# A change to a kernel

A Trainium2 kernel in raw Bass. Each change is traced through the code before it is run; then its result is given, and at the end why.

## The inputs

From the reference program:

~~~python
D_MODEL = 1024
BATCH = 1
SEQ = 512
DEPTH = 2
N_META = 16
BLOCK = 128
N_FRONT = BLOCK - N_META
ROPE_THETA = 500000.0
ROT_FRAC_DIV = 4
EPS = 1e-6
NEG_INF = -1e30
D_FF = 2816
DIFF_HEADS = 4
DIFF_HEAD_DIM = 64
DIFF_V_DIM = 2 * DIFF_HEAD_DIM
DIFF_EPS = 1e-5
MLA_HEADS = 4
MLA_NOPE = 128
MLA_ROPE = 64
MLA_V = 128
MLA_Q_RANK = 256
MLA_KV_RANK = 256
SWA_HEADS = 16
SWA_KV_HEADS = 2
SWA_GROUP = SWA_HEADS // SWA_KV_HEADS
SWA_HEAD_DIM = 64
WINDOW = 128
N_EVEN = (DEPTH + 1) // 2
N_ODD = DEPTH // 2
DIFF_QK_COLS = DIFF_HEADS * 2 * DIFF_HEAD_DIM
DIFF_V_COLS = DIFF_HEADS * DIFF_V_DIM
AB_SPLITS = (DIFF_QK_COLS,
             2 * DIFF_QK_COLS,
             2 * DIFF_QK_COLS + DIFF_V_COLS,
             2 * DIFF_QK_COLS + DIFF_V_COLS + MLA_Q_RANK,
             2 * DIFF_QK_COLS + DIFF_V_COLS + MLA_Q_RANK + MLA_KV_RANK)
AB_IN_COLS = AB_SPLITS[-1] + MLA_ROPE
AB_OUT_COLS = DIFF_V_COLS + MLA_HEADS * MLA_V
SWA_Q_COLS = SWA_HEADS * SWA_HEAD_DIM
~~~

The reference program's inputs, by name, type and shape:

~~~text
x: float32 [1, 512, 1024]
meta_tokens: float32 [16, 1024]
ffn1_norm: float32 [2, 1024]
ffn1_w_gate: float32 [2, 1024, 2816]
ffn1_w_up: float32 [2, 1024, 2816]
ffn1_w_down: float32 [2, 2816, 1024]
mix_norm: float32 [2, 1024]
ab_w_in: float32 [1, 1024, 2112]
diff_lambda_q1: float32 [1, 64]
diff_lambda_k1: float32 [1, 64]
diff_lambda_q2: float32 [1, 64]
diff_lambda_k2: float32 [1, 64]
diff_subln: float32 [1, 128]
mla_q_norm: float32 [1, 256]
mla_w_uq: float32 [1, 256, 768]
mla_kv_norm: float32 [1, 256]
mla_w_ukv: float32 [1, 256, 1024]
ab_w_out: float32 [1, 1024, 1024]
swa_w_qkv: float32 [1, 1024, 1280]
swa_b_qkv: float32 [1, 1280]
swa_sinks: float32 [1, 16]
swa_w_out: float32 [1, 1024, 1024]
swa_b_out: float32 [1, 1024]
ffn2_norm: float32 [2, 1024]
ffn2_w_gate: float32 [2, 1024, 2816]
ffn2_w_up: float32 [2, 1024, 2816]
ffn2_w_down: float32 [2, 2816, 1024]
final_norm: float32 [1024]
~~~

## The kernel

This version passes the check below. Parts that the changes do not touch are left out, as marked.

~~~python
from contextlib import ExitStack
import numpy as np
import concourse.bass as bass
from concourse import mybir
F32 = mybir.dt.float32
F32R = mybir.dt.float32r
BF16 = mybir.dt.bfloat16
ACT = mybir.ActivationFunctionType
ALU = mybir.AluOpType
AX = mybir.AxisListType
P = 128
D = 1024
KD = D // P
META = 16
SEQ = 512
T = META + SEQ
HALF_T = T // 2
F = 2816
FH = F // P // 2
EPS = 1e-6
DIFF_EPS = 1e-5
LAMBDA_INIT = 0.8 - 0.6 * 1.0
DH, DV = 4, 128
MH = 4
MLA_ITEMS = 5 * MH
SH, SD = 16, 64
# ... lines 27 to 32 stand in the diff
NORMS = 7
C_QN, C_KVN, C_SUBLN = NORMS * KD, NORMS * KD + 2, NORMS * KD + 4
C_BQKV = C_SUBLN + 1
C_BOUT = C_BQKV + 10
N_PARAMS = C_BOUT + KD
N_ROW = 4 * 64 + SH
class Span:
    def __init__(self, first):
# ... lines 41 to 44 left out
        else:
            self.width, self.chunks = SEQ, [(0, first)]
            self.stat_starts = [first + P * s for s in range(SEQ // P)]
    def ps(self, pair):
        return pair[:, 0:len(self.chunks), 0:self.width]
    def sb(self, row):
        return row[:, self.first:T].rearrange("p (c n) -> p c n", c=len(self.chunks))
    def ps_at(self, pair, token, n):
        bank = (token - self.first) // self.width
        col = (token - self.first) % self.width
        return pair[:, bank, col:col + n]
ALL = Span(0)
OUT = Span(META)
class Tile:
    def __init__(self, kind, dst, index=0, k=KD, src="x", bias=None):
        self.kind, self.dst, self.index = kind, dst, index
        self.k, self.src, self.bias = k, src, bias
        self.jobs = []
        self.beats = None
        self.aux_ahead = False
    def slot(self):
        return self.o % 2 if self.beats is None or self.aux_ahead else 0
class Item:
    def __init__(self, kind, i, hd, g, p):
        self.kind, self.i, self.hd, self.g, self.p = kind, i, hd, g, p
        self.scale = (192 if kind == "mla" else 64) ** -0.5
# ... lines 71 to 75 left out
            self.blocks = [(0, j, TILE_START[j], j) for j in range(i + 1)]
            per = 4
        self.turns = [self.blocks[j:j + per] for j in range(0, len(self.blocks), per)]
        self.width = META + P * i if i else P
        self.chunks = ([(0, 0, self.width)] if self.width <= 512 else
                       [(c, c * HALF_T, HALF_T) for c in range(2)])
# ... lines 82 to 91 stand in the diff
    for n, unit in enumerate(units[9:]):
# ... lines 93 to 99 stand in the diff
    units += [[Tile("rope_p", "sq", i, bias=2 + i)] for i in range(8)]
    for n, unit in enumerate(units[2:]):
        unit[0].beats = [(), (False, False)] if n == 0 else [(4, 6) if n == 1 else (2, 5), (True, True)]
    units[2][0].aux_ahead = True
    return units
def attention_items(which):
    items = []
    if which == "ab":
        for kind, g0 in (("mla", 0), ("diff", 5)):
# ... lines 109 to 113 left out
def beats_of(items):
    beats = [{} for _ in range(len(items) + 6)]
    for it in items:
# ... lines 117 to 121 left out
        if it.last:
# ... lines 123 to 134 left out
def plan():
# ... lines 136 to 138 left out
    def units(kind, ks, tiles_each, **more):
        st = dict(kind=kind, u0=len(unit_k), o0=at["o"], **more)
# ... lines 141 to 146 left out
    def stats(span, sq):
# ... lines 148 to 151 left out
    def splits_h(st):
        at["norm"] += 1
        st.update(last=True, norm=at["norm"], sq0=at["sq"])
        at["sq"] += KD
    def ffn(n, span):
        at["gated"] = 2 * FH * (n + 1)
        for half in range(2):
            first = half == 0
            units("gu", [KD] * 2 * FH, [1] * 2 * FH, w0=(2 * n + half) * 2 * FH, f0=(2 * n + half) * FH,
                  norm=at["norm"], span=span, stats=stats(span, at["sq"]) if first else None)
            st = units("dn", [FH] * KD, [1] * KD, k=FH, span=span, scale=0.5, weights="dn",
                       w0=(2 * n + half) * KD, act_lo=(2 * n + half + 1) * FH, last=False)
        splits_h(st)
    def projections(which, its_units):
        st = units("proj", [sum(t.k for t in ts) for ts in its_units], [len(ts) for ts in its_units],
                   which=which, units=its_units,
                   pool_from=5 if which == "ab" else 2, norm=at["norm"], act_lo=at["gated"], stats=stats(ALL, at["sq"]))
# ... lines 169 to 220 left out
                it.after = tiles["mv", 3], tiles["mqr", 1], tiles["mv", 3]
# ... lines 222 to 227 left out
        st.update(flat=flat, items=items, beats=beats_of(items), groups=att["g"])
    def out_projection(weights, span, bias):
        st = units("dn", [KD] * KD, [1] * KD, k=KD, span=span, scale=1.0, bias=bias,
                   weights=weights, w0=0, act_lo=None, o_lo=att["g"])
# ... lines 232 to 235 left out
        dn.update(early={c: [k for a, b in blocks for k in a], 1 - c: [k for a, b in blocks for k in b]},
                  early_o_lo=proj["groups"] - (5 if proj["which"] == "ab" else 1))
# ... lines 238 to 253 left out
    stages.append(dict(kind="final", stats=stats(OUT, at["sq"])))
    return stages, unit_k, unit_last
def build(nc, x_t, w_gu, w_dn, w_ab, w_uq, w_ukv, w_abo, w_swa, w_swo, params, row, consts,
# ... lines 257 to 261 left out
    with ctx:
# ... lines 263 to 269 left out
        ROW = T * 4
# ... lines 271 to 284 left out
        rbc = place("rbc", [P, T], F32)
        con = place("con", [P, 3 * P + 2], F32)
        mask_bf = place("mask_bf", [P, 3 * P], BF16)
        par = place("par", [P, N_PARAMS], F32)
# ... lines 289 to 321 left out
        final = place("final", [P, KD, T], F32, at_att + 4 * ROW)
        att = [place(f"att{i}", [P, T], F32, at_att + i * ROW) for i in range(19)]
        mqn, mqr, mkn = att[9:13], att[13:15], att[15:19]
# ... lines 325 to 329 left out
        mv = place("mv", [P, 5, 512], F32, at_att + 19 * ROW + 10240)
# ... lines 331 to 337 left out
        dest = {"dq": dq, "dk": dk, "kr": kr, "mqn": mqn, "mqr": mqr, "mkn": mkn, "dv": dv,
                "mv": mv, "sq": sq, "sk": sk, "sv": sv}
# ... lines 340 to 344 left out
        rbcs = {"x": rbc, "cq": rbc_q, "ckv": rbc_kv}
        dest["craw"] = [craw[:, i, :] for i in range(4)]
# ... lines 347 to 352 left out
        tiles_ps = [ctx.enter_context(nc.psum_tensor(f"tile{i}", [P, 2, 512], F32)) for i in range(2)]
        aux_ps = [ctx.enter_context(nc.psum_tensor(f"aux{i}", [P, 2, 512], F32)) for i in range(2)]
        scores_ps = [tiles_ps[1], aux_ps[0]]
        turn_ps, value_ps = aux_ps[1][:, 0, :], aux_ps[1][:, 1, :]
# ... lines 357 to 359 left out
        def sem(name):
            return ctx.enter_context(nc.semaphore(name))
# ... lines 362 to 367 left out
        tile_out = sem("tile_out")
        aux_full = sem("aux_full")
        aux_out = sem("aux_out")
# ... lines 371 to 396 left out
        sink_exp = sem("sink_exp")
        o_squared = sem("o_squared")
        o_mean = sem("o_mean")
        o_rstd_ready = sem("o_rstd_ready")
        o_taken = sem("o_taken")
        o_ready = sem("o_ready")
# ... lines 403 to 409 stand in the diff
        def landed_count(u):
            return 16 * (u // 2 + 1)
        block = ctx.enter_context(nc.Block())
        @block.sync
        def _(sp):
            sp.dma_start(raw[:, 0, 0:KD * P], w_gu[0, :, :]).then_inc(landed[0], 16)
            sp.dma_start(par[:, :], params).then_inc(params_in, 16)
            for part in range(4):
                ks = slice(part * KD // 4, (part + 1) * KD // 4)
                sp.dma_start(h[:, ks, :], x_t[:, ks, :]).then_inc(h_in[part], 16)
            sp.dma_start(raw[:, 1, 0:KD * P], w_gu[1, :, :]).then_inc(landed[1], 16)
            sp.dma_start(con[:, :], consts).then_inc(consts_in, 16)
            sp.dma_start(mask_bf[:, :], masks).then_inc(consts_in, 16)
            sp.dma_start(lambdas[:, :], row[0:256].partition_broadcast(P)).then_inc(consts_in, 16)
            sp.dma_start(sinks[:, :], row[256:N_ROW].partition_broadcast(P)).then_inc(consts_in, 16)
            sp.dma_start(tab[:, :, :], tables).then_inc(tables_in, 16)
            sources = {"dn": w_dn, "abo": w_abo, "swo": w_swo}
            def load_pairs(src, w0, u0, k, first, last):
                with sp.Fori(first, last) as i:
                    for c in range(2):
                        sp.wait_ge(lo_ready, i * 2 + (u0 + c - 1))
                        sp.dma_start(raw[:, (u0 + c) % 2, 0:k * P],
                                     src[bass.ds(i * 2 + (w0 + c), 1), :, :].rearrange("a p n -> (a p) n")
                                     ).then_inc(landed[(u0 + c) % 2], 16)
            def swap(t):
                sp.wait_ge(tile_out, t.o + 1)
                if t.rope > 1:
                    sp.wait_ge(rope_done, t.rope - 1)
                for start in (0, 64):
                    for to, frm in ((0, 8), (8, 0)):
                        sp.dma_start(swapped[start + to:start + to + 8, :], pre[start + frm:start + frm + 8, :]
                                     ).then_inc(swap_in, 16)
            for st in stages:
                if st["kind"] == "gu":
                    load_pairs(w_gu, st["w0"], st["u0"], KD, 0 if st["u0"] else 1, FH)
                elif st["kind"] == "dn":
                    load_pairs(sources[st["weights"]], st["w0"], st["u0"], st["k"],
                               0 if st["act_lo"] else 2, KD // 2)
                elif st["kind"] == "proj":
# ... lines 449 to 456 left out
                    for n, its_tiles in enumerate(st["units"] + [None]):
                        while loaded < min(n + 4, len(loads)):
                            u = u0 + loaded
                            sp.wait_ge(lo_ready, u - 1)
                            sp.dma_start(raw[:, u % 2, 0:unit_k[u] * P], loads[loaded]).then_inc(landed[u % 2], 16)
                            loaded += 1
# ... lines 463 to 470 stand in the diff
        def _(pe):
            def product(pair, span, blk, slot, x_hi, x_lo, start, stop):
                wh = w_hi[:, slot, blk * P:(blk + 1) * P]
                wl = w_lo[:, slot, blk * P:(blk + 1) * P]
                for n, (w, x) in enumerate(((wh, x_hi), (wh, x_lo), (wl, x_hi))):
                    for bank, t0 in span.chunks:
# ... lines 477 to 479 left out
            def stats_columns(a, span, sq_done):
                pe.wait_ge(summed, sq_done)
                if a >= 2:
                    pe.wait_ge(aux_out, a - 1)
                for j, t0 in enumerate(span.stat_starts):
                    mm = pe.matmul(aux_ps[a % 2][:, 0, j:j + 1], square_sum[:, t0:t0 + P], one_col,
                                   start=True, stop=True)
                mm.then_inc(aux_full, 1)
            def stats_spread(a, span, r):
                pe.wait_ge(rstd_ready, r + 1)
                if a >= 2:
                    pe.wait_ge(aux_out, a - 1)
                for j, t0 in enumerate(span.stat_starts):
                    mm = pe.matmul(span.ps_at(aux_ps[a % 2], t0, P),
                                   rstd[:, j:j + 1].to_broadcast([P, P]), ident, start=True, stop=True)
                mm.then_inc(aux_full, 1)
            def gate_up(st):
                u0, o0, span, norm, s = st["u0"], st["o0"], st["span"], st["norm"], st["stats"]
                first = 0
                if s:
                    for c in range(2):
                        pe.wait_ge(lo_ready, u0 + c + 1)
                        if o0 + c >= 2:
                            pe.wait_ge(tile_out, o0 + c - 1)
                        for k in range(KD):
                            if c == 0:
                                pe.wait_ge(xg_lo_ready, KD * norm + k + 1)
                            mm = product(tiles_ps[(o0 + c) % 2], span, k, (u0 + c) % 2,
# ... lines 508 to 516 left out
                with pe.Fori(first, FH) as f:
                    for c in range(2):
                        pe.wait_ge(lo_ready, f * 2 + (u0 + c + 1))
                        pe.wait_ge(tile_out, f * 2 + (o0 + c - 1))
                        for k in range(KD):
                            mm = product(tiles_ps[(o0 + c) % 2], span, k, (u0 + c) % 2,
                                         xg_hi[:, k, :], xg_lo[:, k, :], k == 0, k == KD - 1)
                        mm.then_inc(tile_full, 1)
            def down(st):
                u0, o0, span, nk = st["u0"], st["o0"], st["span"], st["k"]
                if st["act_lo"]:
                    pe.wait_ge(act_lo_ready, st["act_lo"] - 1)
                else:
                    pe.wait_ge(o_lo, st["o_lo"])
                    for c in range(2):
                        rest = [k for k in range(nk) if k not in st["early"][c]]
                        for k in rest:
                            mm = product(tiles_ps[(o0 + c) % 2], span, k, (u0 + c) % 2,
                                         act_hi[:, k, :], act_lo[:, k, :], False, k == rest[-1])
                        mm.then_inc(tile_full, 1)
                with pe.Fori(0 if st["act_lo"] else 1, KD // 2) as i:
                    for c in range(2):
                        pe.wait_ge(lo_ready, i * 2 + (u0 + c + 1))
                        pe.wait_ge(tile_out, i * 2 + (o0 + c - 1))
# ... lines 541 to 546 left out
            def early_blocks(proj, blocks):
                st = proj["out"]
                for c, k in blocks:
                    if k == st["early"][c][0]:
                        pe.wait_ge(lo_ready, st["u0"] + c + 1)
                        pe.wait_ge(o_lo, st["early_o_lo"])
                        if (st["o0"] + c) % 2 == 0:
                            pe.wait_ge(tile_out, st["o0"])
                            if proj["flat"][-1].jobs:
                                pe.wait_ge(aux_out, proj["flat"][-1].jobs[-1][1] + 1)
                        else:
                            pe.wait_ge(exp_done, proj["last_set"] + 1)
                    product(tiles_ps[(st["o0"] + c) % 2], st["span"], k, (st["u0"] + c) % 2,
                            act_hi[:, k, :], act_lo[:, k, :], k == st["early"][c][0], False)
            def auxiliary(jobs, pair=None):
                for what, a, of in jobs:
                    if what == "columns":
                        stats_columns(a, ALL, of)
                    elif what == "spread":
                        stats_spread(a, ALL, of)
                    else:
                        if of.bias is None:
                            pe.wait_ge(tile_out, of.o + 1)
                        else:
                            pe.wait_ge(biased, of.biased)
                        pe.wait_ge(aux_out, a - 1)
                        to = pair or aux_ps[a % 2]
                        if what == "rotate":
                            rot = rot_m if of.kind == "rope_m" else rot_p
                            for bank, t0 in ALL.chunks:
                                mm = pe.matmul(to[:, bank, 0:HALF_T], rot, pre[:, t0:t0 + HALF_T],
                                               start=True, stop=True)
                        else:
                            for j in range(1, 5):
                                pe.transpose(to[:, 0, (j - 1) * P:j * P],
                                             pre[:, TILE_START[j]:TILE_START[j] + P], ident)
                            mm = pe.transpose(to[:, 1, 0:P], pre[:, 0:P], ident)
                        mm.then_inc(aux_full, 1)
            def scores(it):
                q0 = TILE_START[it.i]
                if it.after:
                    plain, rope, value = it.after
                    if plain:
                        pe.wait_ge(tile_out, plain.o + 1)
                        pe.wait_ge(aux_out, plain.jobs[0][1] + 1)
                    pe.wait_ge(rope_done, rope.rope)
                    pe.wait_ge(aux_out, value.jobs[0][1] + 1)
                    if it.kind == "swa":
                        pe.wait_ge(windows_ready, 1)
                for c, (x, pair, before) in enumerate(it.sets):
# ... lines 597 to 607 left out
                    else:
                        for bank, k0, kn in it.chunks:
                            diagonal = k0 + kn == it.width
                            cols = slot[:, bank, 0:kn]
# ... lines 612 to 624 left out
            def turn_probabilities(it, part):
# ... lines 626 to 632 left out
                for place_in_bank, (kv, _, col, _) in enumerate(it.turns[part]):
                    if it.kind == "swa":
                        src = e_win[:, it.m % 2, kv, col:col + P]
                    elif it.kind == "diff":
                        src = mix[:, it.m % 2, col:col + P]
                    else:
                        src = e_buf[it.m % 2][:, col:col + P]
# ... lines 640 to 685 left out
            def projections(st):
                s, beats = st["stats"], iter(st["beats"])
                n = 0
                for at, its_tiles in enumerate(st["units"]):
# ... lines 690 to 692 left out
                    for t in its_tiles:
                        before = st["flat"][n - 1] if n else None
                        pe.wait_ge(tile_out, t.o if before and before.slot() == t.slot() else t.o - 1)
                        if before and before.beats is not None and before.jobs and not before.aux_ahead:
                            pe.wait_ge(aux_out, before.jobs[-1][1] + 1)
# ... lines 698 to 722 left out
                        if t.beats:
                            if t.beats[1][0]:
                                beat(next(beats))
                            if not t.aux_ahead:
                                auxiliary(t.jobs, tiles_ps[0])
# ... lines 728 to 734 left out
            for st in stages:
                if st["kind"] == "gu":
                    gate_up(st)
                elif st["kind"] == "dn":
                    down(st)
                elif st["kind"] == "proj":
                    projections(st)
                else:
                    s = st["stats"]
                    stats_columns(s["a"], OUT, s["sq"])
                    stats_spread(s["a"] + 1, OUT, s["r"])
        @block.scalar
        def _(act):
            def split_hi(u, k, i=0):
# ... lines 749 to 751 left out
                act.activation(w_hi[:, u % 2, 0:k * P], raw[:, u % 2, 0:k * P], ACT.Copy
                               ).then_inc(hi_ready, 1)
            def residual_hi(norm, d, span):
                row = h[:, bass.ds(d, 1), span.first:T].rearrange("p a n -> p (a n)")
                act.activation(xg_hi[:, bass.ds(d, 1), span.first:T].rearrange("p a n -> p (a n)"), row,
                               ACT.Copy, scale=par[:, bass.ds(d + norm * KD, 1)]).then_inc(xg_hi_ready, 1)
# ... lines 758 to 766 left out
            def gate_up(st):
                u0, o0, f0 = st["u0"], st["o0"], st["f0"]
                span = st["span"]
                def feature(f, i, ks):
                    split_hi(u0 + 2, ks[0], i)
                    act.wait_ge(tile_out, i * 2 + (o0 + 1))
# ... lines 773 to 776 left out
                    act.nop()
                    act.activation(act_hi[:, bass.ds(f, 1), span.first:T].rearrange("p a n -> p (a n)"),
                                   p_buf[:, span.first:T], ACT.Copy).then_inc(act_hi_ready, 1)
# ... lines 780 to 782 left out
            def down(st):
                u0, o0, span = st["u0"], st["o0"], st["span"]
                def pair(i, ks):
                    for c in range(2):
                        if ks:
                            split_hi(u0 + c + 2, ks[c], i)
                        if st["last"] and st["norm"] < NORMS - 1:
# ... lines 790 to 795 stand in the diff
            def exponentials(it):
                for c, (x, pair, _) in enumerate(it.sets):
                    slot = scores_ps[pair]
                    act.wait_ge(max_ready, x + 1)
                    if it.kind == "diff":
                        if it.before[2].kind == "diff":
                            act.wait_ge(mix_ready, it.before[2].mix)
                    elif it.before[2]:
                        act.wait_ge(pt_full, it.before[2].t_end)
                    if it.kind == "swa":
                        lo = 0 if it.i > 1 else P
                        for kv in range(2):
                            k = 2 * it.p + kv
                            ex = act.activation(e_win[:, it.m % 2, kv, lo:2 * P + META],
                                                slot[:, kv, lo:2 * P + META], ACT.Exp,
                                                bias=neg_max[:, it.g % 2, k:k + 1], scale=it.scale,
                                                accum_out=row_sum[:, it.g % 2, k:k + 1])
                    else:
                        k = 2 * it.p + c
                        e = (e_diff[it.m % 2][c] if it.kind == "diff" else e_buf[it.m % 2])[:, :]
                        if len(it.chunks) == 1:
                            dst, src = e[:, 0:it.width], slot[:, 0, 0:it.width]
                        else:
                            dst = e[:, 0:it.width].rearrange("p (c n) -> p c n", c=2)
                            src = slot[:, :, 0:HALF_T]
                        ex = act.activation(dst, src, ACT.Exp, bias=neg_max[:, it.g % 2, k:k + 1],
                                            scale=it.scale, accum_out=row_sum[:, it.g % 2, k:k + 1])
                    ex.then_inc(exp_done, 1)
# ... lines 824 to 829 stand in the diff
                keys = sk[0]
                for kv in range(2):
                    half = slice(64 * kv, 64 * (kv + 1))
                    act.activation(sk_win[half, kv, :, 2 * P:2 * P + META],
                                   keys[half, 0:META].unsqueeze(1).to_broadcast([64, 4, META]), ACT.Copy)
                    for i in range(1, 5):
                        lo = 0 if i > 1 else P
                        k0 = TILE_START[i] - P + lo
                        cp = act.activation(sk_win[half, kv, i - 1, lo:2 * P],
                                            keys[half, k0:k0 + 2 * P - lo], ACT.Copy)
                cp.then_inc(windows_ready, 1)
            def copy_probabilities(it, part):
                pt = (pt_swa if it.kind == "swa" else pt_ab)[:, it.m % 2, :]
                if part == 0 and it.before[2]:
                    act.wait_ge(pv_done, it.before[2].n + 1)
                act.wait_ge(pt_full, it.t0 + part + 1)
                pos, nb = it.turns[part][0][1], len(it.turns[part])
                act.activation(pt[:, pos * P:(pos + nb) * P], turn_ps[:, 0:nb * P], ACT.Copy
                               ).then_inc(pt_out, 1)
            def output_squares(it):
# ... lines 850 to 856 left out
                act.activation(o_mse[:, :], o_ms[:, :], ACT.Copy, scale=1.0 / DV, bias=DIFF_EPS
                               ).then_inc(o_mean, 1)
            def output_hi(it):
                act.wait_ge(o_turned, it.g + 1)
                src = output_ps(it)
                if it.i == 0:
                    k0 = 0 if it.kind == "diff" else 4
                    dst = act_hi[:, k0:k0 + 4, 0:META]
                    src = src.rearrange("p (f q) -> p f q", q=P)[:, :, 0:META]
                else:
                    dst = act_hi[:, it.hd + (4 if it.kind == "mla" else 0), META:T]
                if it.kind == "diff":
                    act.activation(dst, src, ACT.Copy, scale=gain_sub[:, 0:1]).then_inc(o_hi, 1)
                else:
                    act.activation(dst, src, ACT.Copy).then_inc(o_hi, 1)
# ... lines 872 to 885 left out
            def projections(st):
                beats = iter(st["beats"])
                for at, its_tiles in enumerate(st["units"]):
                    u = st["u0"] + at
                    for _ in (its_tiles[0].beats or [()])[0]:
                        beat(next(beats))
# ... lines 892 to 897 stand in the diff
                    for t in its_tiles:
                        if t.kind == "low_rank":
                            act.wait_ge(tile_out, t.o + 1)
                            col = (C_QN, C_QN + 1, C_KVN, C_KVN + 1)[t.index]
                            act.activation(act_hi[:, t.index, :], craw[:, t.index, :], ACT.Copy,
                                           scale=par[:, col:col + 1]).then_inc(low_hi_ready, 1)
                            act.wait_ge(summed, t.sq - 1)
                            act.activation(square[:, :], craw[:, t.index, :], ACT.Square
# ... lines 906 to 908 left out
                for steps in beats:
                    beat(steps)
            for st in stages:
                if st["kind"] == "gu":
                    gate_up(st)
                elif st["kind"] == "dn":
# ... lines 915 to 920 stand in the diff
            def step(ins):
                steps[0] += 1
                ins.then_inc(vec_step, 1)
                dve.wait_ge(vec_step, steps[0])
            def split_lo(u, k, i=0):
                dve.wait_ge(hi_ready, i * 2 + (u + 1))
                dve.tensor_tensor(w_lo[:, u % 2, 0:k * P], raw[:, u % 2, 0:k * P],
                                  w_hi[:, u % 2, 0:k * P], ALU.subtract).then_inc(lo_ready, 1)
            def residual_lo(norm, d, span):
                dve.wait_ge(xg_hi_ready, d + (norm * KD + 1))
                cols = slice(span.first, T)
                dve.scalar_tensor_tensor(
                    out=xg_lo[:, bass.ds(d, 1), cols].rearrange("p a n -> p (a n)"),
                    in0=h[:, bass.ds(d, 1), cols].rearrange("p a n -> p (a n)"),
                    scalar=par[:, bass.ds(d + norm * KD, 1)],
                    in1=xg_hi[:, bass.ds(d, 1), cols].rearrange("p a n -> p (a n)"),
                    op0=ALU.mult, op1=ALU.subtract).then_inc(xg_lo_ready, 1)
            def residual_square(sq0, d, span):
                row = h[:, bass.ds(d, 1), span.first:T].rearrange("p a n -> p (a n)")
                dve.wait_ge(summed, d + sq0)
                dve.tensor_tensor(square[:, span.first:T], row, row, ALU.mult).then_inc(squared, 1)
            def stats_mean(a, span, n_features):
                dve.wait_ge(aux_full, a + 1)
                n = len(span.stat_starts)
                dve.tensor_scalar(mean_sq[:, 0:n], aux_ps[a % 2][:, 0, 0:n], 1.0 / n_features, EPS,
                                  ALU.mult, ALU.add).then_inc(aux_out, 1)
            def stats_take(a, span, dst):
                dve.wait_ge(aux_full, a + 1)
                dve.tensor_copy(span.sb(dst[:, :]), span.ps(aux_ps[a % 2])).then_inc(aux_out, 1)
                dve.wait_ge(aux_out, a + 1)
# ... lines 951 to 964 left out
            for n in range(2):
                step(dve.tensor_tensor(lam_prod[:, :], lambdas[:, 128 * n:128 * n + 64],
                                       lambdas[:, 128 * n + 64:128 * n + 128], ALU.mult))
# ... lines 968 to 974 left out
            step(dve.tensor_scalar(gain_sub[:, :], par[:, C_SUBLN:C_SUBLN + 1], 1.0 - LAMBDA_INIT, None,
                                   ALU.mult))
            step(dve.memset(swapped[:, :], 0.0))
            step(dve.tensor_scalar(neg_sink[:, :], sinks[:, :], -1.0, None, ALU.mult))
            def gate_up(st):
                u0, o0, f0, span, s = st["u0"], st["o0"], st["f0"], st["span"], st["stats"]
                cols = slice(span.first, T)
# ... lines 982 to 984 left out
                def feature(f, i, ks):
                    pair = [tiles_ps[(o0 + c) % 2] for c in range(2)]
                    dve.wait_ge(tile_full, i * 2 + (o0 + 1))
                    dve.tensor_tensor(span.sb(g_buf[:, :]), span.ps(pair[0]), span.sb(rbc[:, :]), ALU.mult
                                      ).then_inc(tile_out, 1)
                    split_lo(u0 + 2, ks[0], i)
                    dve.wait_ge(tile_full, i * 2 + (o0 + 2))
                    dve.tensor_tensor(span.sb(u_buf[:, :]), span.ps(pair[1]), span.sb(rbc[:, :]), ALU.mult
                                      ).then_inc(tile_out, 1)
                    dve.wait_ge(silu_ready, i + (f0 + 1))
                    dve.wait_ge(tile_out, i * 2 + (o0 + 2))
# ... lines 996 to 1006 left out
            def down(st):
                u0, o0, span = st["u0"], st["o0"], st["span"]
                def pair(i, ks):
                    for c in range(2):
                        d = i * 2 + c
                        row = span.sb(h[:, bass.ds(d, 1), :].rearrange("p a n -> p (a n)"))
                        ps = span.ps(tiles_ps[(o0 + c) % 2])
                        dve.wait_ge(tile_full, i * 2 + (o0 + c + 1))
# ... lines 1015 to 1022 left out
                        ins.then_inc(tile_out, 1)
                        if st["last"]:
                            dve.wait_ge(tile_out, i * 2 + (o0 + c + 1))
# ... lines 1026 to 1035 left out
            def place_turned(t, part):
                dst = dest[t.dst][t.index]
                if t.dst in ("dk", "kr"):
                    dve.wait_ge(zeroed, ZEROED["late" if t.dst == "dk" and t.index > 1 else "ab"])
# ... lines 1040 to 1046 left out
            def rotate_partial(t):
                dve.wait_ge(tile_out, t.o + 1)
# ... lines 1049 to 1052 left out
            def auxiliary(jobs, pair=None):
                for what, a, of in jobs:
                    src = pair or aux_ps[a % 2]
                    if what == "columns":
                        stats_mean(a, ALL, 256)
                    elif what == "spread":
                        stats_take(a, ALL, rbc_q if of == stats_of_ab + 1 else rbc_kv)
                    elif what == "rotate":
                        dve.wait_ge(tile_out, of.o + 1)
                        cos, sin = (cos_m, sin_m) if of.kind == "rope_m" else (cos_p, sin_p)
                        step(dve.tensor_tensor(turned[:, :], pre[:, :], cos, ALU.mult))
                        dve.wait_ge(aux_full, a + 1)
                        dve.tensor_tensor(ALL.sb(pre[:, :]), ALL.ps(src), ALL.sb(sin), ALU.mult
                                          ).then_inc(aux_out, 1)
                        dve.wait_ge(aux_out, a + 1)
                        place_turned(of, pre)
                    else:
                        dst = dest[of.dst]
                        dve.wait_ge(zeroed, ZEROED["swa" if of.dst == "sv" else "ab"])
                        cols = slice(of.index * P, (of.index + 1) * P)
                        dve.wait_ge(aux_full, a + 1)
                        dve.tensor_copy(dst[0:META, 0, cols], src[0:META, 1, 0:P])
                        dve.tensor_copy(dst[:, 1:5, cols],
                                        src[:, 0, :].rearrange("p (j n) -> p j n", j=4)
                                        ).then_inc(aux_out, 1)
            def maxima(it):
                for c, (x, pair, _) in enumerate(it.sets):
                    slot = scores_ps[pair]
                    dve.wait_ge(scores_full, x + 1)
                    if it.kind == "swa":
# ... lines 1083 to 1086 left out
                        dve.scalar_tensor_tensor(out=neg_max[:, it.g % 2, k], in0=row_max[:, it.g % 2, k],
                                                 scalar=-it.scale,
                                                 in1=neg_sink[:, 2 * it.hd:2 * it.hd + 2],
                                                 op0=ALU.mult, op1=ALU.min).then_inc(max_ready, 1)
                    else:
                        k = 2 * it.p + c
                        src, axis = ((slot[:, 0, 0:it.width], AX.X) if len(it.chunks) == 1 else
                                     (slot[:, :, 0:HALF_T], AX.XY))
                        step(dve.tensor_reduce(row_max[:, it.g % 2, k:k + 1], src, axis, ALU.max))
                        dve.tensor_scalar(neg_max[:, it.g % 2, k:k + 1], row_max[:, it.g % 2, k:k + 1],
                                          -it.scale, None, ALU.mult).then_inc(max_ready, 1)
# ... lines 1098 to 1103 left out
            def combine(it):
# ... lines 1105 to 1113 left out
                dve.scalar_tensor_tensor(out=mix[:, it.m % 2, 0:w], in0=e_diff[it.m % 2][1][:, 0:w],
                                         scalar=coef[:, 1:2], in1=e_diff[it.m % 2][0][:, 0:w],
                                         op0=ALU.mult, op1=ALU.add).then_inc(mix_ready, 1)
# ... lines 1117 to 1132 left out
            def output_norm(it):
                dve.wait_ge(o_rstd_ready, it.g - 4)
                o = o_nat[:, :].rearrange("p (f d) -> p f d", d=P)
                dve.tensor_tensor(o, o, o_rstd[:, :].unsqueeze(2).to_broadcast([P, 4, P]), ALU.mult
                                  ).then_inc(o_ready, 1)
            def output_lo(it):
                dve.wait_ge(o_hi, it.g + 1)
                src = output_ps(it)
                if it.i == 0:
                    k0 = 0 if it.kind == "diff" else 4
                    hi, lo = (x[:, k0:k0 + 4, 0:META] for x in (act_hi, act_lo))
                    src = src.rearrange("p (f q) -> p f q", q=P)[:, :, 0:META]
                else:
                    hi, lo = (x[:, it.hd + (4 if it.kind == "mla" else 0), META:T] for x in (act_hi, act_lo))
                if it.kind == "diff":
                    dve.scalar_tensor_tensor(out=lo, in0=src, scalar=gain_sub[:, 0:1], in1=hi,
                                             op0=ALU.mult, op1=ALU.subtract).then_inc(o_lo, 1)
                else:
                    dve.tensor_tensor(lo, src, hi, ALU.subtract).then_inc(o_lo, 1)
# ... lines 1152 to 1157 left out
            def projections(st):
                turned_last, to_rotate = 0, None
                s, beats = st["stats"], iter(st["beats"])
                stats_mean(s["a"], ALL, D)
                stats_take(s["a"] + 1, ALL, rbc)
                for at, its_tiles in enumerate(st["units"]):
                    u = st["u0"] + at
                    for t in its_tiles:
# ... lines 1166 to 1171 left out
                        pair = tiles_ps[t.slot()]
                        dve.wait_ge(tile_full, t.o + 1)
                        if t.kind.startswith("rope") or t.kind == "value":
                            dst = pre
                        else:
                            dst = dest[t.dst][t.index]
                        r = rbcs[t.src]
                        if dst is pre and turned_last:
                            dve.wait_ge(rope_done, turned_last)
                        dve.tensor_tensor(ALL.sb(dst[:, :]), ALL.ps(pair), ALL.sb(r[:, :]), ALU.mult
                                          ).then_inc(tile_out, 1)
                        if t.bias is not None:
                            col = C_BQKV + t.bias
                            dve.wait_ge(tile_out, t.o + 1)
                            dve.tensor_scalar(pre[:, :], pre[:, :], par[:, col:col + 1], None, ALU.add
# ... lines 1187 to 1189 left out
                            beat(next(beats))
                        if t is its_tiles[-1] and at < st["pool_from"]:
                            split_lo(u + 2, unit_k[u + 2])
                        if t.kind == "low_rank":
                            col = (C_QN, C_QN + 1, C_KVN, C_KVN + 1)[t.index]
                            dve.wait_ge(low_hi_ready, t.low)
# ... lines 1196 to 1202 stand in the diff
                            turned_last = t.rope
                        if t.beats and t.beats[1][1]:
                            beat(next(beats))
                for steps in beats:
                    beat(steps)
            dve.wait_ge(tables_in, 16)
            for st in stages:
                if st["kind"] == "gu":
                    gate_up(st)
                elif st["kind"] == "dn":
                    down(st)
                elif st["kind"] == "proj":
                    projections(st)
# ... lines 1216 to 1227 stand in the diff
            def sum_squares(sq0, n, span, taken):
                if taken:
                    pool.wait_ge(aux_full, taken)
                cleared[0] += 1
                pool.memset(square_sum[:, :], 0.0).then_inc(sum_clear, 1)
                pool.wait_ge(sum_clear, cleared[0])
                cols = slice(span.first, T)
                with pool.Fori(0, n) as d:
                    pool.wait_ge(squared, d + (sq0 + 1))
                    pool.tensor_tensor(square_sum[:, cols], square_sum[:, cols], square[:, cols], ALU.add
                                       ).then_inc(summed, 1)
                    pool.wait_ge(summed, d + (sq0 + 1))
            def rstd_of(a, r, n):
                pool.wait_ge(aux_out, a + 1)
                pool.tensor_tensor(rstd[:, 0:n], mean_sq[:, 0:n], minus_half.to_broadcast([P, n]), ALU.pow
                                   ).then_inc(rstd_ready, 1)
            def zeros(*rows):
                for row in rows:
                    zero_steps[0] += 1
                    pool.memset(row, 0.0).then_inc(zeroed, 1)
                    pool.wait_ge(zeroed, zero_steps[0])
            def halves(*pairs):
                return [row for a, b in pairs for row in (a[64:P, :], b[0:64, :])]
# ... lines 1251 to 1266 left out
            def projections(st, taken):
                beats = iter(st["beats"])
                for at, its_tiles in enumerate(st["units"]):
                    u = st["u0"] + at
                    for t in its_tiles:
                        if t.kind == "low_rank" and t.index % 2 == 1:
                            sum_squares(t.sq - 2, 2, ALL, taken)
                            a = t.jobs[-1][1]
                            rstd_of(a, stats_of_ab + 1 + t.index // 2, 6)
                            taken = a + 1
                        if t.beats:
                            for _ in t.beats[0]:
# ... lines 1279 to 1284 left out
                        elif t is its_tiles[-1] and at >= st["pool_from"]:
# ... lines 1286 to 1291 left out
            for st in stages:
                s = st.get("stats")
# ... lines 1294 to 1296 left out
                if st["kind"] == "proj":
                    pool.wait_ge(act_lo_ready, st["act_lo"])
                    if st["which"] == "ab":
                        zeros(dv[:, 0, :], mv[:, 0, :], *halves(kr[0], *dk[0:2]))
                    else:
                        zeros(sv[:, 0, :], e_win[:, :, :, 2 * P + META:3 * P],
                              sk_win[64:P, 0, :, :], sk_win[0:64, 1, :, :])
                if st["kind"] == "dn" and st["last"]:
                    if not st["act_lo"]:
                        pool.wait_ge(o_lo, st["o_lo"])
# ... lines 1307 to 1312 stand in the diff
    rot = np.zeros((2, P, P), f)
    for n, half in ((0, 8), (1, 32)):
        for start in (0, 64):
            for j in range(half):
                rot[n, start + half + j, start + j] = 1.0
                rot[n, start + j, start + half + j] = 1.0
    con = np.concatenate([np.eye(P, dtype=f), rot[0], rot[1], np.ones((P, 1), f),
                          np.full((P, 1), -0.5, f)], axis=1)
    tab = np.zeros((P, 4, T), f)
    pos = np.arange(T, dtype=f)
    for n, width in ((0, 16), (1, 64)):
        inv = np.power(f(500000.0), -np.arange(0, width, 2, dtype=f) / f(width)).astype(f)
        ang = pos[:, None] * inv[None, :]
        cos, sin = np.cos(ang).astype(f), np.sin(ang).astype(f)
# ... lines 1327 to 1334 left out
    q, k = np.arange(P)[:, None], np.arange(P)[None, :]
    masks = np.concatenate([np.eye(P), np.where(k > q, 0.0, MASKED), np.where(k <= q, 0.0, MASKED)],
                           axis=1).astype(mybir.dt.np(BF16))
    return con, tab, masks
def kernel(**inputs):
    from concourse import bacc
    from concourse.bass_utils import run_bass_kernel_spmd
    x = {k: np.asarray(v) for k, v in inputs.items()}
    def units(w):
        kk, m = w.shape
        return np.ascontiguousarray(w.reshape(kk // P, P, m // P, P).transpose(2, 1, 0, 3)
                                    ).reshape(m // P, P, kk)
    def cols(v):
        return v.reshape(-1, P).T
    gu, dn = [], []
    for layer, name in ((0, "ffn1"), (0, "ffn2"), (1, "ffn1"), (1, "ffn2")):
        pair = np.stack([units(x[name + "_w_gate"][layer]), units(x[name + "_w_up"][layer])], axis=1)
        gu.append(pair.reshape(2 * pair.shape[0], P, D))
        down = x[name + "_w_down"][layer]
        dn += [units(down[half * FH * P:(half + 1) * FH * P]) for half in range(2)]
    w = x["ab_w_in"][0]
    cut = np.split(w, [512, 1024, 1536, 1792, 2048], axis=1)
# ... lines 1357 to 1365 stand in the diff
                                    ).reshape(len(t) // n, P, n * 256)
    def by_pair(v):
        lead = v.shape[:-1]
        q = v[..., :1024].reshape(*lead, 2, 8, 64)
        q = np.swapaxes(q, -3, -2).reshape(*lead, 1024)
        return np.concatenate([v[..., 1024:], q], axis=-1)
    swo = np.swapaxes(x["swa_w_out"][0].reshape(2, 8, 64, D), 0, 1).reshape(D, D)
    norms = [x["ffn1_norm"][0], x["mix_norm"][0], x["ffn2_norm"][0], x["ffn1_norm"][1],
             x["mix_norm"][1], x["ffn2_norm"][1], x["final_norm"]]
    params = np.concatenate([cols(v) for v in norms] +
                            [cols(x["mla_q_norm"][0]), cols(x["mla_kv_norm"][0]), cols(x["diff_subln"][0]),
                             cols(by_pair(x["swa_b_qkv"][0])), cols(x["swa_b_out"][0])], axis=1)
    row = np.concatenate([x["diff_lambda_q1"][0], x["diff_lambda_k1"][0], x["diff_lambda_q2"][0],
                          x["diff_lambda_k2"][0], x["swa_sinks"][0].reshape(2, 8).T.reshape(-1)])
    tokens = np.concatenate([x["meta_tokens"], x["x"][0]], axis=0)
    con, tab, masks = shape_constants()
    arrays = {
        "x_t": tokens.T.reshape(KD, P, T).transpose(1, 0, 2),
        "w_gu": np.concatenate(gu), "w_dn": np.concatenate(dn), "w_ab": units(w_ab),
        "w_uq": grouped(uq, 3), "w_ukv": grouped(ukv, 4), "w_abo": units(x["ab_w_out"][0]),
        "w_swa": units(by_pair(x["swa_w_qkv"][0])), "w_swo": units(swo),
        "params": params, "row": row, "consts": con, "tables": tab, "masks": masks,
# ... lines 1388 to 1390 left out
    for name, a in arrays.items():
        arrays[name] = np.ascontiguousarray(a)
        args[name] = nc.dram_tensor(name, a.shape, mybir.dt.from_np(a.dtype), kind="ExternalInput").ap()
    args["out"] = nc.dram_tensor("out", (P, KD, SEQ), F32, kind="ExternalOutput").ap()
    build(nc, **args)
    got = run_bass_kernel_spmd(nc, [arrays], core_ids=[0]).results[0]["out"]
    return np.ascontiguousarray(got.transpose(2, 1, 0).reshape(1, SEQ, D))
~~~

## The check

Each version is built for the chip and then run in the instruction-level simulator with its race detector on. The run must end, and the outputs must be finite and agree with the reference within bounds. A version can fail by a data race, a semaphore race, a deadlock, NaN or inf, wrong values, a read of memory that it has not written, or a refusal by the build. The simulator fills memory that was never written with NaN and refuses most reads of bytes that still belong to an earlier tile.

## Change 1, to the kernel above

~~~diff
--- before.py
+++ after.py
@@ -27,6 +27,7 @@
 KT_MAX = FH
 SPREAD_AT = 2
 LATE = KD - 2
+POOL_FINAL = 2
 ZEROED = {"ab": 8, "late": 12, "swa": 16}
 TILE_START = [0] + [META + P * i for i in range(4)]
 MASKED = -1e30
@@ -82,10 +83,10 @@
 def ab_units():
     units = [[Tile("low_rank", "craw", i)] for i in range(4)]
     units += [[Tile("rope_m", "kr")]]
-    uq = [Tile("plain", "mqn", i, 2, "cq") for i in range(4)]
-    uq += [Tile("rope_m", "mqr", i, 2, "cq") for i in range(2)]
-    ukv = [Tile("plain", "mkn", i, 2, "ckv") for i in range(4)]
-    ukv += [Tile("value", "mv", i, 2, "ckv") for i in range(4)]
+    qn = [Tile("plain", "mqn", i, 2, "cq") for i in range(4)]
+    qr = [Tile("rope_m", "mqr", i, 2, "cq") for i in range(2)]
+    uq = [qn[0], qr[0], qn[1], qn[2], qr[1], qn[3]]
+    ukv = [t for i in range(4) for t in (Tile("plain", "mkn", i, 2, "ckv"), Tile("value", "mv", i, 2, "ckv"))]
     units += [uq[0:3], uq[3:6], ukv[0:4], ukv[4:8]]
     for i in range(4):
         units += [[Tile("rope_s", "dq", i)], [Tile("rope_s", "dk", i)], [Tile("value", "dv", i)]]
@@ -93,7 +94,7 @@
         if unit[0].kind == "value":
             unit[0].beats = [(4,) if n < 9 else (), (True, True)]
         else:
-            unit[0].beats = [(3, 6) if 0 < n < 9 else (4,), (True, False)]
+            unit[0].beats = [(3, 6) if 0 < n < 9 else (6,) if n == 0 else (4,), (True, False)]
     return units
 def swa_units():
     units = [[Tile("rope_p", "sk", bias=0)], [Tile("value", "sv", bias=1)]]
@@ -403,7 +404,9 @@
         o_turned = sem("o_turned")
         o_hi = sem("o_hi")
         o_lo = sem("o_lo")
+        final_gained = sem("final_gained")
         final_ready = sem("final_ready")
+        final_pool = sem("final_pool")
         zeroed = sem("zeroed")
         stored = sem("stored")
         vec_step = sem("vec_step")
@@ -463,8 +466,11 @@
                         for t in its_tiles or []:
                             if t.kind == "rope_s":
                                 swap(t)
-            for d in range(KD):
-                sp.wait_ge(final_ready, d + 1)
+            for d in (2, 3, 0, 4, 5, 1, 6, 7):
+                if d < POOL_FINAL:
+                    sp.wait_ge(final_pool, d + 1)
+                else:
+                    sp.wait_ge(final_ready, d - POOL_FINAL + 1)
                 sp.dma_start(out[:, d, :], final[:, d, META:T]).then_inc(stored, 16)
             sp.wait_ge(stored, 16 * KD)
         @block.tensor
@@ -790,6 +796,14 @@
                             act.wait_ge(tile_out, i * 2 + (o0 + c + 1))
                             act.nop()
                             residual_hi(st["norm"], i * 2 + c, span)
+                        elif st["last"]:
+                            act.wait_ge(tile_out, i * 2 + (o0 + c + 1))
+                            act.nop()
+                            row = h[:, bass.ds(i * 2 + c, 1), META:T].rearrange("p a n -> p (a n)")
+                            gained = final[:, bass.ds(i * 2 + c, 1), META:T].rearrange("p a n -> p (a n)")
+                            act.activation(gained, row, ACT.Copy,
+                                           scale=par[:, bass.ds(i * 2 + ((NORMS - 1) * KD + c), 1)]
+                                           ).then_inc(final_gained, 1)
                 with act.Fori(0, KD // 2 - 1) as i:
                     pair(i, (st["k"], st["k"]))
                 pair(KD // 2 - 1, unit_k[u0 + KD:u0 + KD + 2])
@@ -824,6 +838,14 @@
                 if it.kind == "swa" and it.last:
                     act.wait_ge(sink_sum, it.hd + 1)
                     act.activation(sink_e[:, :], sink_s[:, :], ACT.Exp).then_inc(sink_exp, 1)
+            def take_values(t):
+                dst, (_, a, _) = dest[t.dst], t.jobs[0]
+                cols = slice(t.index * P, (t.index + 1) * P)
+                src = tiles_ps[0]
+                act.wait_ge(aux_full, a + 1)
+                act.activation(dst[0:META, 0, cols], src[0:META, 1, 0:P], ACT.Copy)
+                act.activation(dst[:, 1:5, cols], src[:, 0, :].rearrange("p (j n) -> p j n", j=4),
+                               ACT.Copy).then_inc(aux_out, 1)
             def key_windows(t):
                 act.wait_ge(rope_done, t.rope)
                 act.wait_ge(zeroed, ZEROED["swa"])
@@ -892,6 +914,8 @@
                     after = (its_tiles[0].beats or [(), ()])[1]
                     if any(after):
                         beat(next(beats))
+                    if its_tiles[0].beats and its_tiles[0].kind == "value":
+                        take_values(its_tiles[0])
                     split_hi(u + 2, unit_k[u + 2])
                     if at == 1 and st["which"] == "swa":
                         key_windows(st["flat"][0])
@@ -915,6 +939,11 @@
                     down(st)
                 elif st["kind"] == "proj":
                     projections(st)
+                else:
+                    a = st["stats"]["a"] + 1
+                    act.wait_ge(aux_full, a + 1)
+                    act.activation(rbc[:, META:T], aux_ps[a % 2][:, 0, 0:SEQ], ACT.Copy
+                                   ).then_inc(final_gained, 1)
         @block.vector
         def _(dve):
             steps = [0]
@@ -1196,7 +1225,8 @@
                             dve.scalar_tensor_tensor(out=act_lo[:, t.index, :], in0=craw[:, t.index, :],
                                                      scalar=par[:, col:col + 1], in1=act_hi[:, t.index, :],
                                                      op0=ALU.mult, op1=ALU.subtract).then_inc(low_lo_ready, 1)
-                        auxiliary(t.jobs, None if t.beats is None else aux_ps[1] if t.aux_ahead else tiles_ps[0])
+                        if not (t.beats and t.kind == "value"):
+                            auxiliary(t.jobs, None if t.beats is None else aux_ps[1] if t.aux_ahead else tiles_ps[0])
                         if t.kind == "rope_s":
                             to_rotate = t
                         if t.kind.startswith("rope"):
@@ -1216,12 +1246,12 @@
                 else:
                     s = st["stats"]
                     stats_mean(s["a"], OUT, D)
-                    stats_take(s["a"] + 1, OUT, rbc)
-                    for d in range(KD):
-                        col = (NORMS - 1) * KD + d
-                        dve.scalar_tensor_tensor(out=final[:, d, META:T], in0=h[:, d, META:T],
-                                                 scalar=par[:, col:col + 1], in1=rbc[:, META:T],
-                                                 op0=ALU.mult, op1=ALU.mult).then_inc(final_ready, 1)
+                    dve.wait_ge(aux_full, s["a"] + 2)
+                    dve.wait_ge(final_gained, KD)
+                    rstd_ps = aux_ps[(s["a"] + 1) % 2][:, 0, 0:SEQ]
+                    for d in range(POOL_FINAL, KD):
+                        dve.tensor_tensor(final[:, d, META:T], final[:, d, META:T], rstd_ps, ALU.mult
+                                          ).then_inc(final_ready, 1)
         @block.gpsimd
         def _(pool):
             cleared, zero_steps = [0], [0]
@@ -1307,6 +1337,12 @@
                     sum_squares(st["sq0"], KD, st["span"], taken)
                 elif st["kind"] == "proj":
                     taken = projections(st, taken)
+                elif st["kind"] == "final":
+                    pool.wait_ge(final_gained, KD + 1)
+                    for d in range(POOL_FINAL):
+                        pool.tensor_tensor(final[:, d, META:T], final[:, d, META:T], rbc[:, META:T], ALU.mult
+                                           ).then_inc(final_pool, 1)
+                        pool.wait_ge(final_pool, d + 1)
     return nc
 def shape_constants():
     f = np.float32
@@ -1357,9 +1393,9 @@
     by_head = [part[:, P * i:P * (i + 1)] for i in range(4) for part in cut[0:3]]
     w_ab = np.concatenate([cut[3], cut[4], cut[5], cut[5]] + by_head, axis=1)
     uq = x["mla_w_uq"][0].reshape(256, MH, 192)
-    uq = np.concatenate([uq[:, :, :128].reshape(256, 512), uq[:, :, 128:].reshape(256, 256)], axis=1)
-    ukv = x["mla_w_ukv"][0].reshape(256, MH, 256)
-    ukv = np.concatenate([ukv[:, :, :128].reshape(256, 512), ukv[:, :, 128:].reshape(256, 512)], axis=1)
+    uq = np.concatenate([part for i in (0, 2) for part in
+                         (uq[:, i, :128], uq[:, i, 128:], uq[:, i + 1, 128:], uq[:, i + 1, :128])], axis=1)
+    ukv = x["mla_w_ukv"][0]
     def grouped(w, n):
         t = units(w)
         return np.ascontiguousarray(t.reshape(len(t) // n, n, P, 256).transpose(0, 2, 1, 3)
~~~

### Trace

1. The diff, hunk by hunk.
- `POOL_FINAL = 2`: splits the final rows between Pool (0, 1) and Vector (2 to 7).
- `ab_units`: reorders the uq and ukv tiles. The first beat position at n == 0 becomes 6.
- Semaphores `final_gained` and `final_pool` are added.
- Sync: stores `final` in order 2, 3, 0, 4, 5, 1, 6, 7.
- Scalar `down`: in the last stage, writes gain*h into `final` and increments `final_gained`.
- Scalar `take_values`: moves `tiles_ps[0]` to `dv`, increments `aux_out`. Called after the beat of a value unit.
- Scalar final: copies `aux_ps[a % 2]` bank 0 into `rbc`, increments `final_gained`.
- Vector projections: skips `auxiliary` for value tiles with beats.
- Vector final: multiplies rows 2 to 7 in place by the PSUM spread.
- Pool final: multiplies rows 0 and 1 by `rbc`.
- Host: reorders the uq columns and leaves ukv in its natural order.

2. Do host weights match the tiles? For i = 0 the host yields head 0 nope (128), rope 0 and rope 1 (64 + 64), head 1 nope. The tiles are `qn[0], qr[0], qn[1]`. For i = 2 they are `qn[2], qr[1], qn[3]`, again equal. The 1024 ukv columns are k0, v0, k1, v1 and so on, 128 each, which matches the interleaved list. `grouped(uq, 3)` and `grouped(ukv, 4)` still cut 6 and 8 tiles into two units each.

3. Do attention waits still cover the reordered tiles? `it.after = tiles["mv", 3], tiles["mqr", 1], tiles["mv", 3]` waits for the last ukv tile's `tile_out` and `aux_out`, plus `rope_done` of qr1. The tiles mkn3, v0 to v2 and qn3 all have a smaller `o`. The job placement of the `spread` for ckv stands in left-out lines. The printed lines show no fault.

4. Does `take_values` race with the zero fill of `dv[:, 0, :]`? The removed path had `dve.wait_ge(zeroed, ...)`, and Scalar has none. For dv0, Scalar waits `aux_full >= a + 1`. PE reaches that increment after waiting `tile_out >= t.o + 1`, which Vector gives after placing `kr`, where it waited `zeroed >= 8`. The eight fills are dv, mv and six halves. So the fill precedes Scalar by the chain Pool, Vector, PE, Scalar.

5. May Vector overwrite `pre` while PE transposes it? Vector used to wait `aux_full` itself. For the next tile, dq1, Vector waits `tile_full`. PE starts that tile only after `pe.wait_ge(aux_out, before.jobs[-1][1] + 1)`, taken because dv0 has beats and jobs. That increment follows Scalar's read, which follows the transposes. The same wait guards `tiles_ps[0]`. After dv3 no further tile in this stage writes `pre`.

6. Now `aux_out` has two incrementing engines; can a count be met by the wrong one? The job before dv0 is mv3's, done by Vector ahead of dv0's own `tile_out`, on which PE waits before the transposes. Between dv0 and dv1 the wait of step 5 holds PE. After dv3, `early_blocks` waits for `flat[-1].jobs[-1][1] + 1` before the pair-0 tile. The two engines' increments are therefore ordered.

7. Does Scalar's new wait close a cycle? At a dv unit, PE runs its beat and then the transposes. Scalar runs the same beat, then `take_values`, then `split_hi(u + 2)`. Vector does not wait for either in the removed place, and proceeds to its beat. PE needs nothing from `split_hi(u + 2)` before the transposes of u. No cycle appears in the printed lines. Position 6 for the first beat is inside the eight k blocks.

8. Last `down`: at norm 6 = NORMS - 1 the `elif` runs. Trips i = 0, 1, 2 in the Fori and the tail i = 3 give d = 0 to 7, with the gain column 48 + d. Each waits `tile_out >= i * 2 + o0 + c + 1`, the increment given by Vector's update of `h[d]`. `final_gained` reaches 8. The operands are fp32 in SBUF with a `[P, 1]` scale. `final` occupies eight rows at `at_att + 4 * ROW`; whether an FFN buffer shares them is in left-out placement lines and stays open.

9. Final stage counts. Sync waits `final_ready >= 1` for d = 2 and 6 for d = 7, out of six Vector increments. `final_pool` reaches 1 and 2 for d = 0 and 1. Pool waits `final_gained >= 9`, so both gained rows and the `rbc` copy are done, and it touches SBUF only. OUT has one chunk of 512 in bank 0, so the `[P, 512]` shapes agree.

10. Is the spread bank read by two engines at once? Let b = `s["a"] + 1`. Scalar does:
`act.wait_ge(aux_full, a + 1)` with its a = b, then reads `aux_ps[b % 2][:, 0, 0:SEQ]`.
Vector does `dve.wait_ge(aux_full, s["a"] + 2)`, the same value b + 1, then `dve.wait_ge(final_gained, KD)`, value 8. It then reads `aux_ps[b % 2][:, 0, 0:SEQ]` for d = 2 to 7.
The eight increments come from `down`, long before the spread. The ninth follows Scalar's PSUM read, but Vector does not wait for 9. Both engines are released by the one PE increment `aux_full = b + 1`.

11. Does any other line separate these reads? Vector's preceding `stats_mean` is on the other aux pair and is needed for rstd, so it is over by then. Scalar's preceding work is the last `residual`-like row, also over. Neither engine waits for the other, so a 512-column Scalar read and the first Vector multiply start together in all four quadrants of one bank. The Trainium skill's PSUM page states that ScalarE and VectorE in one bank and quadrant at once collide, read against read included, and that readers then get wrong data. The earlier form had Vector alone read this bank through `stats_take`.

12. Does Scalar's write to `rbc` race with old readers? Vector's last `rbc` reads are in `gate_up`, before its `down` updates and the squares that feed `aux_full`. That pair is ordered.

13. Weighing: the weights, the moved value copies and the counts hold. The unordered Scalar and Vector reads of `aux_ps[b % 2]` bank 0 occur on essentially every schedule, since one increment frees both. The remaining doubt is whether the check treats two reads of a bank as a conflict, plus the unseen placement of `final`. The forecast is a PSUM bank conflict in the final stage.

Verdict before the run: it fails with a data race (chance of passing: 36 in 100).

### Result

The version failed with a data race.

~~~text
PsumBankConflict: PSUM bank conflict (core 0): DVE READ(aux0) and the earlier Activation READ(aux0) both use PSUM bank 4, partitions 0-31, and nothing orders them: the earlier instruction is Activation instruction #842 and engine DVE is only synchronized with Activation instructions through #841.
Prior Instruction I-8458 : ACT Activation wait:S[aux_full]>=39 out=[dt.float32@rbc_59_set+16:[[528, 128], [1, 512]]] in=[dt.float32@aux0_set:[[1024, 128], [1, 512]], 0, 1, 0] func=ActivationFunctionType.Copy  update:S[final_gained]++1
Current Instruction I-10733 : DVE TensorTensor wait:S[final_gained]>=8 out=[dt.float32@final_88_set+1072:[[4224, 128], [1, 512]]] in=[dt.float32@final_88_set+1072:[[4224, 128], [1, 512]], dt.float32@aux0_set:[[1024, 128], [1, 512]]] op=AluOpType.mult  update:S[final_ready]++1
~~~

## Trying a fix

Step 10 found it. Activation #842 is its Scalar copy, waiting `aux_full` >= 39, so b = 38 and the bank is in `aux0`; the DVE multiply waits only `final_gained` >= 8. Vector must wait for the ninth increment, which that copy itself posts.

~~~diff
--- before.py
+++ after.py
@@ -1248,5 +1248,5 @@
                     stats_mean(s["a"], OUT, D)
                     dve.wait_ge(aux_full, s["a"] + 2)
-                    dve.wait_ge(final_gained, KD)
+                    dve.wait_ge(final_gained, KD + 1)
                     rstd_ps = aux_ps[(s["a"] + 1) % 2][:, 0, 0:SEQ]
                     for d in range(POOL_FINAL, KD):
~~~

Scalar alone increments `final_gained`: eight gained rows, then the copy to `rbc`. Count 9 therefore means that the PSUM read is complete before Vector reads the bank. The copy waits only for `aux_full`, so no cycle arises, and Pool already waits for 9. The remaining risk is a fault after the first Vector multiply, in the Pool rows, the stores or the compared values; the printed counts of 6 and 2 agree. Chance of passing: 93 in 100.

The patched version passed the check.

The run confirms that waiting for nine closes the reported conflict and that no second fault shows under this check; the patched version was not run on a chip. The patch cures the fault and keeps the change's split of the final rows. What it gives up is the overlap of the copy with Vector's multiplies, and that overlap was the fault. The cause's "Vector must wait for the ninth increment" is too strong: holding Scalar's copy behind Vector's last bank read would also order them.

## Why change 1 failed

The rule is the PSUM page's: ScalarE and VectorE may not access one bank and quadrant at the same time, two reads included. Before the change Vector alone read the spread, once, and its multiplies then read `rbc` in SBUF. A chip would be harmed when the reads overlap: the page reports measured ScalarE-read with VectorE-read raising `PSUM_COLLISION`, mostly with wrong data for the readers. This kernel was not run on a chip.

The trace in hindsight. The forecast was right. Step 10 decided it by comparing the wait of 8 with the ninth increment; step 11 added the read-against-read rule.

Step 11 is false in "Neither engine waits for the other": Vector waits for eight Scalar increments of `final_gained`, and what it lacks is the ninth, the copy's.

The doubt in step 13 whether two reads count is settled by the message. The placement of `final`, left open in step 8, is settled for the simulator only, since the patched version keeps those writes and passes. Steps 3, 5, 6 and 7 rested partly on left-out job and beat lines; that pass supports them, again for the simulator only.

To carry over. When a change lets two of TensorE, ScalarE and VectorE use one PSUM bank in the same quadrant, check that the later access waits, directly or through a chain of waits, for the earlier one to complete, even when both are reads. A shared "full" count, or a count met by the other engine's earlier instructions, does not by itself order the two accesses.
